# A change to a kernel

A Trainium2 kernel in Tile. Each change is traced through the code before it is run; then its result is given, and at the end why.

## The inputs

From the reference program:

~~~python
D_MODEL = 2048
BATCH = 1
SEQ = 256
DEPTH = 1
NSA_HEADS = 8
NSA_GROUPS = 2
NSA_HPG = NSA_HEADS // NSA_GROUPS
NSA_HD = 128
CMP_LEN = 32
CMP_STRIDE = 16
CMP_HID = 256
SLC_LEN = 64
SLC_TOPK = 16
WINDOW = 512
Q_BLOCK = 128
ML_HEADS = 4
ML_DQK = 128
ML_DV = 256
ML_CHUNK = 64
ML_CONV = 4
D_FF = 5632
FFN_CONV = 3
ALPHA = (2 * DEPTH) ** 0.25
BETA = (8 * DEPTH) ** -0.25
LN_EPS = 1e-5
NEG_INF = -1e30
IN_SIZES = (NSA_HEADS * NSA_HD, 3 * 2 * NSA_GROUPS * NSA_HD, 3 * NSA_HEADS,
            2 * ML_HEADS * ML_DQK, ML_HEADS * ML_DV, 2 * ML_HEADS, ML_HEADS * ML_DV, 2 * D_MODEL)
IN_COLS = (NSA_HEADS * NSA_HD + 3 * 2 * NSA_GROUPS * NSA_HD + 3 * NSA_HEADS
           + 2 * ML_HEADS * ML_DQK + ML_HEADS * ML_DV + 2 * ML_HEADS + ML_HEADS * ML_DV + 2 * D_MODEL)
kernel_name = "nsa_mlstm_convffn_hybrid"
_drawn_inputs = setup_inputs
def setup_inputs(seed: int = 0) -> dict:
    key = jax.random.key(seed)
    ks = jax.random.split(key, 24)
    def nrm(k, shape, scale):
        return jax.random.normal(k, shape, jnp.float32) * scale
    d = D_MODEL
    ml_qk_w = 2 * ML_HEADS * ML_DQK
    f_bias = jnp.linspace(3.0, 6.0, ML_HEADS)[None, :] + nrm(ks[9], (DEPTH, ML_HEADS), 0.1)
    i_bias = nrm(ks[10], (DEPTH, ML_HEADS), 0.1)
    return {
        "x": nrm(ks[0], (BATCH, SEQ, d), 1.0),
        "c": nrm(ks[1], (BATCH, d), 1.0),
        "w_ada": nrm(ks[2], (DEPTH, d, 6 * d), d ** -0.5),
        "b_ada": nrm(ks[3], (DEPTH, 6 * d), 0.01),
        "w_in": nrm(ks[4], (DEPTH, d, IN_COLS), d ** -0.5),
        "cmp_pe": nrm(ks[5], (DEPTH, 2, CMP_LEN, NSA_HD), 0.02),
        "cmp_w1": nrm(ks[6], (DEPTH, 2, CMP_LEN * NSA_HD, CMP_HID), (CMP_LEN * NSA_HD) ** -0.5),
        "cmp_w2": nrm(ks[7], (DEPTH, 2, CMP_HID, NSA_HD), CMP_HID ** -0.5),
        "ml_conv_w": nrm(ks[8], (DEPTH, ML_CONV, ml_qk_w), ML_CONV ** -0.5),
        "ml_conv_b": nrm(ks[11], (DEPTH, ml_qk_w), 0.01),
        "ml_gate_b": jnp.concatenate([i_bias, f_bias], axis=-1),
        "ml_norm_g": 1.0 + nrm(ks[12], (DEPTH, ML_HEADS * ML_DV), 0.02),
        "w_br_nsa": nrm(ks[13], (DEPTH, NSA_HEADS * NSA_HD, d), (NSA_HEADS * NSA_HD) ** -0.5),
        "w_br_ml": nrm(ks[14], (DEPTH, ML_HEADS * ML_DV, d), (ML_HEADS * ML_DV) ** -0.5),
        "w_o": nrm(ks[15], (DEPTH, d, d), BETA * d ** -0.5),
        "w_up": nrm(ks[16], (DEPTH, d, 2 * D_FF), d ** -0.5),
        "ffn_conv_w": nrm(ks[17], (DEPTH, FFN_CONV, D_FF), FFN_CONV ** -0.5),
        "ffn_conv_b": nrm(ks[18], (DEPTH, D_FF), 0.01),
        "w_down": nrm(ks[19], (DEPTH, D_FF, d), BETA * D_FF ** -0.5),
        "ln_g": 1.0 + nrm(ks[20], (DEPTH, 2, d), 0.02),
        "ln_b": nrm(ks[21], (DEPTH, 2, d), 0.01),
    }
def setup_inputs(seed=0):
    import zlib
    import numpy as np
    out = dict(_drawn_inputs(seed))
    spreads = {}
    factors = {'b_ada': 6.782,
     'cmp_pe': 198.59,
     'ml_conv_b': 23.334,
     'ml_norm_g': 92.963,
     'ffn_conv_b': 22.893,
     'ln_b': 3.865}
    for name, (base, spread) in spreads.items():
        noise = np.random.default_rng([zlib.crc32(name.encode()), seed]).standard_normal(out[name].shape)
        drawn = base * np.exp(spread * noise) if base else spread * noise
        out[name] = __import__('jax').numpy.asarray(drawn.astype(out[name].dtype))
    for name, factor in factors.items():
        out[name] = (out[name] * factor).astype(out[name].dtype)
    return out
~~~

## The kernel

This version passes the check below. Parts that the changes do not touch are left out, as marked.

~~~python
from contextlib import ExitStack
import concourse.bass as bass
import concourse.tile as tile
from concourse import mybir
from concourse._compat import with_exitstack
F32 = mybir.dt.float32
F32R = mybir.dt.float32r
AF = mybir.ActivationFunctionType
ALU = mybir.AluOpType
AX = mybir.AxisListType
PSUM = bass.MemoryType.PSUM
P = 128
S = 256
D = 2048
KD = D // P
H, G, HPG, HD = 8, 2, 4, 128
NCMP = 15
CMP_LEN, CMP_STRIDE = 32, 16
MH, MDV = 4, 256
DFF = 5632
KF = DFF // P
ALPHA = 2 ** 0.25
EPS = 1e-5
NEG = -1e30
# ... lines 25 to 34 stand in the diff
    nc = tc.nc
    dbg = dbg or {}
    def dump(name, ap):
        if name in dbg:
            nc.sync.dma_start(dbg[name], ap)
    p0 = ctx.enter_context(tc.tile_pool(name="p0", bufs=1))
    wp = ctx.enter_context(tc.tile_pool(name="wp", bufs=1))
    psm = ctx.enter_context(tc.tile_pool(name="psm", bufs=4, space=PSUM))
    psa = ctx.enter_context(tc.tile_pool(name="psa", bufs=4, space=PSUM))
    cst = p0.tile([P, C_N], F32, name="cst")
    prm = p0.tile([P, R_N], F32, name="prm")
    nc.sync.dma_start(prm, d["prm"])
    nc.sync.dma_start(cst, d["cst"])
# ... lines 48 to 53 stand in the diff
    def t2(shape, name, dt=F32):
        return p0.tile(shape, dt, name=name, tag="t2", bufs=7)
    def bank(pool, name, dt=F32):
# ... lines 57 to 73 stand in the diff
        mm(ps, a, xt[:, k, 1, :], False, False)
        mm(ps, b, xt[:, k, 0, :], False, stop)
    def mm_a(ps, xt, k, t, wh, wl, start, stop):
        xh, xl = xt[:, k, 0, t * P:(t + 1) * P], xt[:, k, 1, t * P:(t + 1) * P]
        mm(ps, xh, wh, start, False)
        mm(ps, xh, wl, False, False)
        mm(ps, xl, wh, False, stop)
    def rstd(var, out_ap, n, nm):
# ... lines 82 to 90 left out
    cs = p0.tile([P, KD], F32, name="cs")
    nc.scalar.activation(cs, prm[:, R_C:R_C + KD], AF.Silu)
    modc = p0.tile([P, 6, KD], F32, name="modc")
    def ada_partial(u):
        acc = [p0.tile([P, 512], F32, name="acc%d" % i, tag="acc%d" % i) for i in range(2)]
        for i in range(8):
            t = load(d["w_ada"][u * 8 + i])
            for j in range(2):
                sc = cs[:, 2 * i + j:2 * i + j + 1]
                w = t[:, j * 512:(j + 1) * 512]
                if i == 0:
                    nc.vector.tensor_scalar(acc[j], w, sc, None, op0=ALU.mult)
                else:
                    nc.vector.scalar_tensor_tensor(acc[j], w, sc, acc[j], op0=ALU.mult, op1=ALU.add)
# ... lines 105 to 119 stand in the diff
                                 prm[:, R_BADA + c0:R_BADA + c0 + 2])
        nc.vector.tensor_scalar(modc[:, m_sc, 2 * p:2 * p + 2], modc[:, m_sc, 2 * p:2 * p + 2],
                                1.0, None, op0=ALU.add)
        yield
    def ada_rows(u, dst, col, c):
        for r in ada_partial(u):
            if r is None:
                yield
        acc = r
        bt = t2([P, 512], "badar")
        nc.sync.dma_start(bt, d["b_ada"][0:1, col:col + 512].to_broadcast([P, 512]))
        ps = bank(psa, "ps_adar")
        for j in range(2):
            mm(ps, ones, acc[j], j == 0, j == 1)
        nc.vector.tensor_add(dst[:, c * 512:(c + 1) * 512], ps, bt)
        yield
    def run_all(g):
        for _ in g:
            pass
# ... lines 139 to 146 stand in the diff
                self.credit -= 1
                try:
                    next(self.q[0])
                except StopIteration:
                    self.q.pop(0)
                    self.credit += 1
        def drain(self):
            while self.q:
                run_all(self.q.pop(0))
            self.credit = 0.0
    tk = Ticker()
    gst = ExitStack()
    pg = gst.enter_context(tc.tile_pool(name="pg", bufs=1))
    hT = p0.tile([P, KD, 2, S], F32R, name="hT", tag="hT")
# ... lines 161 to 172 stand in the diff
        rstd(mv[:, 1:2], mv[:, 2:3], 1, nm)
# ... lines 174 to 181 stand in the diff
            for t in range(2):
# ... lines 183 to 197 stand in the diff
    identr = pa.tile([P, P], F32R, name="identr")
    maskr = pa.tile([P, P], F32R, name="maskr")
    nc.vector.tensor_copy(identr, ident)
    nc.vector.tensor_copy(maskr, msk)
# ... lines 202 to 209 stand in the diff
        if i < 4:
            return KT[:, i - 2].rearrange("p t w k -> p w t k"), "kt"
        if i < 8:
# ... lines 213 to 228 stand in the diff
                    ps = bank(psm, "ps_b")
                for k in range(kn):
                    mm_b(ps[:, (b % 2) * S:(b % 2 + 1) * S], wh, wl, bb * kn + k, hT, k0 + k,
                         k == 0, k == kn - 1)
                if b % 2 == 1:
                    dst, kind = dest_b(b // 2)
                    src = (ps.rearrange("p (w t k) -> p w t k", w=2, t=2) if kind
                           else ps.rearrange("p (a b) -> p a b", a=2))
                    if gi == 0:
# ... lines 238 to 248 stand in the diff
                        mm_a(pss[t][:, :AW], hT, k, t, wh[:, i * AW:(i + 1) * AW],
                             wl[:, i * AW:(i + 1) * AW], k == k0, k == k0 + kn - 1)
            for t in range(2):
                dst = projA[:, t, c * AW:(c + 1) * AW]
                if gi == 0:
# ... lines 254 to 338 stand in the diff
    gb = pa.tile([P, 8], F32, name="gb")
    nc.sync.dma_start(gb, d["ml_gate_b"][0:1, :].to_broadcast([P, 8]))
    gif = pa.tile([P, 2, 8], F32, name="gif")
    nc.vector.tensor_tensor(gif, projA[:, :, A_IF:A_IF + 8], gb[:, None, :].to_broadcast([P, 2, 8]),
                            op=ALU.add)
    sm = pa.tile([P, 8, 2, 4], F32, name="sm")
    lf, mn, fc, uc, mc, em, den, rr = [sm[:, i] for i in range(8)]
# ... lines 346 to 348 left out
    nc.scalar.activation(lf, lf, AF.Ln, bias=1.0)
    nc.vector.tensor_sub(lf, mn, lf)
    ps = bank(psa, "ps_F")
    mm(ps[:, 0:4], upper, lf[:, 0, :], True, True)
    mm(ps[:, 4:8], ones, lf[:, 0, :], True, False)
    mm(ps[:, 4:8], upper, lf[:, 1, :], False, True)
    nc.vector.tensor_copy(fc, ps[:, :8].rearrange("p (a b) -> p a b", a=2))
    nc.vector.tensor_sub(uc, gif[:, :, 0:4], fc)
    ps = bank(psa, "ps_uT")
    for t in range(2):
# ... lines 359 to 365 stand in the diff
        nc.tensor.transpose(ps[:, t * 4:(t + 1) * 4], mT[:, t * P:(t + 1) * P], ident[:4, :4])
# ... lines 367 to 373 stand in the diff
        for h in range(H):
            mm(ps[:, (t * H + h) * 16:(t * H + h + 1) * 16], accQ[:, h, t * P:(t + 1) * P],
               kcT[:, h // HPG, :], True, True)
    cadd = cst[:, C_CADD:C_CADD + 32].rearrange("p (t n) -> p t n", t=2)
    c01 = cst[:, C_C01:C_C01 + 32].rearrange("p (t n) -> p t n", t=2)
    nc.vector.tensor_tensor(Pc, ps[:, :256].rearrange("p (t h n) -> p t h n", t=2, h=H),
                            cadd[:, :, None, :].to_broadcast([P, 2, H, 16]), op=ALU.add)
    Pf = Pc.rearrange("p t h n -> p (t h) n")
    nc.vector.tensor_reduce(sc8[:, 0, :], Pf, axis=AX.X, op=ALU.max)
    nc.vector.tensor_tensor(Pf, Pf, sc8[:, 0, :, None].to_broadcast([P, 16, 16]), op=ALU.subtract)
    nc.scalar.activation(Pf, Pf, AF.Exp, scale=SCALE)
# ... lines 385 to 395 left out
    def nsa_probs(g, t):
        Pt = []
        l8 = pa.tile([P, 4, 2], F32, name="l8", tag="l8", bufs=2)
        nm = pa.tile([P, 4, 2], F32, name="nm", tag="nm", bufs=2)
        mr = maskr[:, None, :]
        for b in range(2 if t == 0 else 4):
# ... lines 402 to 421 left out
            if t == 0:
                for i in range(2):
                    for w in range(2):
                        nc.scalar.activation(pt[:, i, w, :], src[:, i, w, :], AF.Exp,
                                             bias=nm[:, 2 * b + i, w:w + 1], scale=SCALE,
                                             accum_out=l8[:, 2 * b + i, w:w + 1])
            else:
                for w in range(2):
                    nc.scalar.activation(pt[:, :, w, :], src[:, :, w, :], AF.Exp,
                                         bias=nm[:, b, w:w + 1], scale=SCALE,
# ... lines 432 to 441 left out
    def nsa_out(g, t, Pt):
        psy = bank(psa, "ps_y")
        first = True
        for tt in range(t + 1):
            for w in range(2):
# ... lines 447 to 454 left out
                first = False
        ps = bank(psa, "ps_cT")
        for hh in range(HPG):
            nc.tensor.transpose(ps[:16, hh * P:(hh + 1) * P], Pc[:, t, g * HPG + hh, :], ident)
        pT = t2([P, 512], "pT")
        evac(pT[:16], ps[:16])
        mm(psy, vcm[:, g, :], pT[:16], False, True)
        src = psy.rearrange("p (h k) -> p h k", h=HPG)
# ... lines 463 to 472 stand in the diff
        for c0, cn, t0 in ((0, 256, 0), (256, 128, 128)):
            mm(ps[:, c0:c0 + cn], ident[0:4, h:h + 1].to_broadcast([4, P]), nT4[:, t0:t0 + cn], True, False)
            mm(ps[:, c0:c0 + P], maskr, identr, False, True)
        W = t2([P, 384], "W%d" % h)
# ... lines 477 to 484 stand in the diff
        pn = bank(psa, "ps_n")
        pd = bank(psa, "ps_d")
        v = lambda t: projA[:, t, A_MV + h * MDV:A_MV + (h + 1) * MDV]
        mm(pn[:, 0:256], W[:, 0:P], v(0), True, True)
        mm(pn[:, 256:512], W[:, P:2 * P], v(0), True, False)
        mm(pn[:, 256:512], W[:, 2 * P:3 * P], v(1), False, True)
        mm(pd[:, 0:1], W[:, 0:P], ones[:, 0:1], True, True)
        mm(pd[:, 1:2], W[:, P:2 * P], ones[:, 0:1], True, False)
# ... lines 493 to 514 left out
    def ml_out(h):
        ps = bank(psa, "ps_yT")
        for c in range(2):
            for t in range(2):
                nc.tensor.transpose(ps[:, (2 * c + t) * P:(2 * c + t + 1) * P],
                                    num[:, h, t, c * P:(c + 1) * P], ident)
        src = ps.rearrange("p (c s) -> p c s", c=2)
        hi = y_mlT[:, 2 * h:2 * h + 2, 0, :]
        nc.scalar.copy(hi, src)
        nc.vector.tensor_sub(y_mlT[:, 2 * h:2 * h + 2, 1, :], src, hi)
    Ws = []
    for h in range(MH):
# ... lines 527 to 532 stand in the diff
    ml_norm()
# ... lines 534 to 539 stand in the diff
                for h in range(2 * g, 2 * g + 2):
                    ml_out(h)
    fill(NG0)
    dump("y_nsaT", y_nsaT.bitcast(F32))
    dump("y_mlT", y_mlT.bitcast(F32))
    ast.close()
# ... lines 546 to 553 stand in the diff
        if j < NG0:
# ... lines 555 to 616 stand in the diff
    for c in range(4):
        n2 = pm.tile([P, 2, 512], F32, name="n2", tag="n2", bufs=2)
        for t in range(2):
            nc.scalar.activation(n2[:, t, :], xz[:, t, c * 512:(c + 1) * 512], AF.Identity,
                                 bias=mv2[t][:, 1:2], scale=mv2[t][:, 2:3])
        for pp in range(2):
            ps = bank(psa, "ps_n2")
            for i in range(2):
                for t in range(2):
# ... lines 626 to 673 stand in the diff
    return a.transpose(3, 0, 2, 1, 4)
def _pack_a(w, cw):
    import numpy as np
    K, N = w.shape
    a = w.reshape(K // (2 * P), 2, P, N // cw, cw).transpose(3, 0, 2, 1, 4)
    return np.ascontiguousarray(a).reshape(N // cw * (K // (2 * P)), P, 2 * cw)
def pack(inputs):
# ... lines 681 to 685 left out
    i = np.arange(P)
    c[:, C_ID:C_ID + P] = np.eye(P)
    c[:, C_U:C_U + P] = i[:, None] <= i[None, :]
    c[:, C_ONE:C_ONE + P] = 1.0
    c[:, C_MASK:C_MASK + P] = np.where(i[None, :] > i[:, None], NEG, 0.0)
    n = np.arange(16)
    for t in range(2):
# ... lines 693 to 698 stand in the diff
    q[:, R_BADA:R_BADA + 96] = f["b_ada"][0].reshape(96, P).T
    q[:, R_CW:R_CW + 32] = f["ml_conv_w"][0].reshape(4, 8, P).transpose(2, 1, 0).reshape(P, 32)
    q[:, R_CB:R_CB + 8] = f["ml_conv_b"][0].reshape(8, P).T
    q[:, R_FW:R_FW + 3 * KF] = f["ffn_conv_w"][0].reshape(3, KF, P).transpose(2, 1, 0).reshape(P, 3 * KF)
    q[:, R_FB:R_FB + KF] = f["ffn_conv_b"][0].reshape(KF, P).T
    q[:, R_PE:R_PE + 64] = f["cmp_pe"][0].transpose(2, 0, 1).reshape(P, 64)
    r["prm"] = q
# ... lines 706 to 723 left out
    kv = lambda br, k, g: w[:, 1024 + ((br * 2 + k) * 2 + g) * P:1024 + ((br * 2 + k) * 2 + g + 1) * P]
# ... lines 725 to 730 left out
    for prs in GROUPS:
        rows = slice(prs[0] * 2 * P, (prs[-1] + 1) * 2 * P)
        kn = 2 * len(prs)
        nb = 8 // kn
        a = _pack_b(bc[rows], kn).reshape(NBLK // nb, nb, P, kn * P)
        tb.append(a.transpose(0, 2, 1, 3).reshape(NBLK // nb, P, 1024))
        ta.append(_pack_a(ac[rows], AW))
    r["w_in_b"] = np.concatenate(tb)
    r["w_in_a"] = np.concatenate(ta)
    mg = np.stack([_pack_b(w[:, 5664:7712], 8), _pack_b(w[:, 7712:], 8)], 1)
# ... lines 741 to 752 stand in the diff
    import numpy as _np
    import concourse.bacc as _bacc
    import concourse.tile as _tile
    from concourse import mybir as _mybir
    from concourse.bass_utils import run_bass_kernel_spmd as _run
    nc = _bacc.Bacc("TRN2", target_bir_lowering=False, num_devices=1)
# ... lines 759 to 768 left out
~~~

## The check

Each version is built for the chip and then run in the instruction-level simulator with its race detector on. The run must end, and the outputs must be finite and agree with the reference within bounds. A version can fail by a data race, a semaphore race, a deadlock, NaN or inf, wrong values, a read of memory that it has not written, or a refusal by the build. The simulator fills memory that was never written with NaN and refuses most reads of bytes that still belong to an earlier tile. Tile gives a tile its slot at its first write; tiles of one tag take their slots in the order in which the code first writes them, while other ready work may be reordered; a deadlock over slots is found when the kernel is built.

## Change 1, to the kernel above

~~~diff
--- before.py
+++ after.py
@@ -25,10 +25,14 @@
 SCALE = HD ** -0.5
 GROUPS = [[0], [1], [2, 3], [4, 5], [6, 7]]
 NBLK = 24
+NDOWN = 3 * 11 + 2 * 6
+WB = (5, 4, 4)
+NG0 = 6
+PE_UNITS = (0, 2, 4, 6)
 ACOLS = 2592
 AW = 432
 A_IF, A_V, A_MV, A_MO = 24, 32, 544, 1568
-C_ID, C_U, C_ONE, C_MASK, C_CADD, C_C01, C_N = 0, 128, 256, 384, 512, 544, 576
+C_ID, C_U, C_ONE, C_MASK, C_CADD, C_C01, C_SEL, C_N = 0, 128, 256, 384, 512, 544, 576, 608
 (R_C, R_BADA, R_CW, R_CB, R_FW, R_FB, R_PE, R_N) = (0, 16, 112, 144, 152, 284, 328, 392)
 @with_exitstack
 def build(ctx: ExitStack, tc: tile.TileContext, d, out, dbg=None):
@@ -48,6 +52,8 @@
     ident = cst[:, C_ID:C_ID + P]
     upper = cst[:, C_U:C_U + P]
     ones = cst[:, C_ONE:C_ONE + P]
+    sel4 = cst[:, C_SEL:C_SEL + 32]
+    qsel = cst[:, C_SEL:C_SEL + 1]
     msk = cst[:, C_MASK:C_MASK + P]
     def mm(o, lhsT, rhs, start, stop):
         nc.tensor.matmul(o, lhsT, rhs, start=start, stop=stop)
@@ -57,17 +63,23 @@
         return pool.tile([P, 512], dt, name=name, tag="b")
     def load(src):
         n = src.shape[-1]
-        t = wp.tile([P, 1024], F32, name="w", tag="w", bufs=4)
+        t = wp.tile([P, 1024], F32, name="w", tag="w", bufs=WB[0])
         nc.sync.dma_start(t[:, :n], src)
         return t
     def load_split(src):
         n = src.shape[-1]
         t = load(src)
-        wh = wp.tile([P, 1024], F32R, name="wh", tag="wh", bufs=3)
-        wl = wp.tile([P, 1024], F32R, name="wl", tag="wl", bufs=3)
+        wh = wp.tile([P, 1024], F32R, name="wh", tag="wh", bufs=WB[1])
+        wl = wp.tile([P, 1024], F32R, name="wl", tag="wl", bufs=WB[2])
         nc.scalar.copy(wh[:, :n], t[:, :n])
         nc.vector.tensor_sub(wl[:, :n], t[:, :n], wh[:, :n])
         return wh, wl
+    def split_into(t, hi, lo):
+        nc.scalar.copy(hi, t)
+        nc.vector.tensor_sub(lo, t, hi)
+    def mm_c(ps, wh, wl, i, xt, k, start, stop):
+        mm(ps, wh[:, i * P:(i + 1) * P], xt[:, k].rearrange("p a b -> p (a b)"), start, False)
+        mm(ps[:, 0:S], wl[:, i * P:(i + 1) * P], xt[:, k, 0, :], False, stop)
     def mm_b(ps, wh, wl, i, xt, k, start, stop):
         a, b = wh[:, i * P:(i + 1) * P], wl[:, i * P:(i + 1) * P]
         mm(ps, a, xt[:, k, 0, :], start, False)
@@ -105,15 +117,33 @@
             if i < 7:
                 yield
         yield acc
+    def ada_pe(u):
+        ps = bank(psa, "ps_adp")
+        for i in range(8):
+            t = load(d["w_ada"][u * 8 + i])
+            for j in range(2):
+                k = 2 * i + j
+                q = 32 * (k % 4)
+                mm(ps[q:q + 32, :], cs[:, k:k + 1].to_broadcast([P, 32]), t[:, j * 512:(j + 1) * 512],
+                   k < 4, k >= 12)
+            if i < 7:
+                yield
+        acc = t2([P, 512], "adp")
+        nc.scalar.copy(acc, ps)
+        yield acc
     def ada_cols(u, m_sh, m_sc, p):
-        for r in ada_partial(u):
+        pe = u in PE_UNITS
+        for r in (ada_pe if pe else ada_partial)(u):
             if r is None:
                 yield
         acc = r
         ps = bank(psa, "ps_ada")
         for b in range(4):
-            for j in range(2):
-                mm(ps[:, b:b + 1], acc[j][:, b * P:(b + 1) * P], ones[:, 0:1], j == 0, j == 1)
+            if pe:
+                mm(ps[:, b:b + 1], acc[:, b * P:(b + 1) * P], qsel, True, True)
+            else:
+                for j in range(2):
+                    mm(ps[:, b:b + 1], acc[j][:, b * P:(b + 1) * P], ones[:, 0:1], j == 0, j == 1)
         for i, m in ((0, m_sh), (1, m_sc)):
             c0 = m * KD + 2 * p
             nc.vector.tensor_add(modc[:, m, 2 * p:2 * p + 2], ps[:, 2 * i:2 * i + 2],
@@ -139,8 +169,8 @@
     class Ticker:
         def __init__(self):
             self.q, self.credit = [], 0.0
-        def add(self, g):
-            self.q.append(g)
+        def add(self, g, front=False):
+            self.q.insert(0 if front else len(self.q), g)
         def tick(self, n):
             self.credit += n
             while self.credit >= 1 and self.q:
@@ -161,12 +191,18 @@
     nT = pg.tile([P, KD, S], F32, name="nT", tag="u16")
     xt = p0.tile([P, 2, D], F32, name="xt", tag="t16")
     for t in range(2):
-        nc.sync.dma_start(xt[:, t, :], d["x"][t * P:(t + 1) * P, :])
+        for c in (0, 1024):
+            nc.sync.dma_start(xt[:, t, c:c + 1024], d["x"][t * P:(t + 1) * P, c:c + 1024])
+    first_units = [(p, ada_cols(p, 0, 1, p)) for p in GROUPS[0]]
+    for _, g_ in first_units:
+        run_all(g_)
     def ln_stats(src, nm):
         st = p0.tile([P, 4, 6], F32, name="st_" + nm, tag="st", bufs=2)
         for c in range(4):
             nc.vector.bn_stats(st[:, c, :], src[:, c * 512:(c + 1) * 512])
         return ln_aggr(st, nm)
+    def nmr(mv):
+        nc.vector.tensor_scalar(mv[:, 1:2], mv[:, 0:1], mv[:, 2:3], -1.0, op0=ALU.mult, op1=ALU.mult)
     def ln_aggr(st, nm):
         mv = p0.tile([P, 3], F32, name="mv_" + nm, tag="mv", bufs=4)
         nc.vector.bn_aggr(mv[:, 0:2], st)
@@ -174,8 +210,10 @@
         return mv
     for t in range(2):
         mv = ln_stats(xt[:, t, :], "x%d" % t)
-        nc.vector.tensor_scalar(xt[:, t, :], xt[:, t, :], mv[:, 0:1], mv[:, 2:3],
-                                op0=ALU.subtract, op1=ALU.mult)
+        nmr(mv)
+        for c in range(0, D, 512):
+            nc.scalar.activation(xt[:, t, c:c + 512], xt[:, t, c:c + 512], AF.Identity,
+                                 bias=mv[:, 1:2], scale=mv[:, 2:3])
     for p in range(8):
         ps = bank(psa, "ps_nT")
         for i in range(2):
@@ -183,15 +221,18 @@
                 nc.tensor.transpose(ps[:, (2 * i + t) * P:(2 * i + t + 1) * P],
                                     xt[:, t, (2 * p + i) * P:(2 * p + i + 1) * P], ident)
         nc.scalar.copy(nT[:, 2 * p:2 * p + 2, :], ps.rearrange("p (a b) -> p a b", a=2))
-    def modulate(dst, src_of, m_sh, m_sc, p, nm):
+    def modulate(dst, src_of, m_sh, m_sc, p, act):
         tmp = t2([P, 2, S], "hm")
         for i in range(2):
             k = 2 * p + i
-            nc.vector.tensor_scalar(tmp[:, i, :], src_of(i), modc[:, m_sc, k:k + 1],
-                                    modc[:, m_sh, k:k + 1], op0=ALU.mult, op1=ALU.add)
+            if i == 0 and not act:
+                nc.vector.tensor_scalar(tmp[:, i, :], src_of(i), modc[:, m_sc, k:k + 1],
+                                        modc[:, m_sh, k:k + 1], op0=ALU.mult, op1=ALU.add)
+            else:
+                nc.scalar.activation(tmp[:, i, :], src_of(i), AF.Identity, bias=modc[:, m_sh, k:k + 1],
+                                     scale=modc[:, m_sc, k:k + 1])
         nc.scalar.copy(dst[:, 2 * p:2 * p + 2, 0, :], tmp)
         nc.vector.tensor_sub(dst[:, 2 * p:2 * p + 2, 1, :], tmp, dst[:, 2 * p:2 * p + 2, 0, :])
-    NG0 = 8
     gates0 = pg.tile([P, NG0, 512], F32, name="gates0")
     ast = ExitStack()
     pa = ast.enter_context(tc.tile_pool(name="pa", bufs=1))
@@ -202,8 +243,61 @@
     accC = pa.tile([P, 4, S], F32, name="accC", tag="c4")
     KT = pa.tile([P, G, 2, 2, P], F32, name="KT")
     accQ = pa.tile([P, H, S], F32, name="accQ")
-    accM = pa.tile([P, 8, S], F32, name="accM", tag="m8", bufs=2)
+    accM = pa.tile([P, 8, S], F32, name="accM", tag="m8")
     projA = pa.tile([P, 2, ACOLS], F32, name="projA")
+    def conv():
+        for b in range(8):
+            cw = lambda j: prm[:, R_CW + 4 * b + j:R_CW + 4 * b + j + 1]
+            y = t2([P, S], "cvt")
+            nc.scalar.activation(y, accM[:, b, :], AF.Identity, bias=prm[:, R_CB + b:R_CB + b + 1],
+                                 scale=cw(3))
+            for j in (2, 1, 0):
+                sh = 3 - j
+                nc.vector.scalar_tensor_tensor(y[:, sh:], accM[:, b, :S - sh], cw(j), y[:, sh:],
+                                               op0=ALU.mult, op1=ALU.add)
+            nc.scalar.activation(accM[:, b, :], y, AF.Silu)
+    kcT = pa.tile([P, 2, 16], F32, name="kcT")
+    vcm = pa.tile([16, 2, P], F32, name="vcm")
+    def compress():
+        gTs = []
+        w2t = pa.tile([P, 2, 2, P], F32, name="w2t")
+        nc.sync.dma_start(w2t, d["cmp_w2"].rearrange("p (a b c) -> p a b c", a=2, b=2))
+        for kv in range(2):
+            xe = pa.tile([P, 32, 2, 16], F32, name="xe", tag="xe")
+            nc.vector.memset(xe, 0.0)
+            ch = accC[:, 2 * kv:2 * kv + 2, :].rearrange("p g (n q) -> p q g n", q=16)
+            for a in range(2):
+                pe = prm[:, R_PE + 32 * kv + 16 * a:R_PE + 32 * kv + 16 * a + 16]
+                for g in range(2):
+                    nc.vector.tensor_tensor(xe[:, 16 * a:16 * a + 16, g, 0:NCMP],
+                                            ch[:, :, g, a:a + NCMP],
+                                            pe[:, :, None].to_broadcast([P, 16, NCMP]), op=ALU.add)
+            ps = bank(psa, "ps_hid")
+            for i in range(8):
+                t = load(d["cmp_w1"][kv * 8 + i])
+                for l in range(4):
+                    mm(ps[32 * l:32 * l + 32, :256],
+                       xe[:, 4 * i + l, :, :].rearrange("p g n -> p (g n)"),
+                       t[:, l * 256:(l + 1) * 256], i == 0, i == 7)
+                yield
+            hp = t2([P, 256], "hp")
+            nc.vector.tensor_copy(hp, ps[:, :256])
+            ps = bank(psa, "ps_hs")
+            for ho in range(2):
+                mm(ps[:, ho * 32:(ho + 1) * 32], hp[:, ho * P:(ho + 1) * P], sel4, True, True)
+            gt = pa.tile([P, 2, 32], F32, name="gT%d" % kv)
+            nc.scalar.activation(gt, ps[:, :64].rearrange("p (a b) -> p a b", a=2), AF.Gelu_apprx_tanh)
+            gTs.append(gt)
+        ps = bank(psa, "ps_kc")
+        for ho in range(2):
+            mm(ps[:, :32], w2t[:, 0, ho, :], gTs[0][:, ho, :], ho == 0, ho == 1)
+        nc.vector.tensor_copy(kcT, ps[:, :32].rearrange("p (a b) -> p a b", a=2))
+        ps = bank(psa, "ps_vc")
+        for g in range(2):
+            for ho in range(2):
+                mm(ps[:16, g * P:(g + 1) * P], gTs[1][:, ho, g * 16:(g + 1) * 16], w2t[:, 1, ho, :],
+                   ho == 0, ho == 1)
+        nc.vector.tensor_copy(vcm, ps[:16, :2 * P].rearrange("p (a b) -> p a b", a=2))
     def dest_b(i):
         if i < 2:
             return accC[:, 2 * i:2 * i + 2, :], None
@@ -213,16 +307,26 @@
             return accQ[:, 2 * i - 8:2 * i - 6, :], None
         return accM[:, 2 * i - 16:2 * i - 14, :], None
     tb = ta = 0
+    def ada_mod(p):
+        if p not in GROUPS[0]:
+            yield from ada_cols(p, 0, 1, p)
+        modulate(hT, lambda i: nT[:, 2 * p + i, :], 0, 1, p, True)
+        yield
+    for p in GROUPS[0]:
+        run_all(ada_mod(p))
     for gi, prs in enumerate(GROUPS):
-        for p in prs:
-            run_all(ada_cols(p, 0, 1, p))
-            modulate(hT, lambda i: nT[:, 2 * p + i, :], 0, 1, p, "h%d" % p)
+        nxt = GROUPS[gi + 1] if gi + 1 < len(GROUPS) else []
+        if nxt:
+            for p in nxt:
+                tk.add(ada_mod(p))
+        rate = 8.8 * len(nxt) / (12 * len(prs)) if nxt else 0.9
         kn = 2 * len(prs)
         k0 = 2 * prs[0]
         nb = 8 // kn
         for b0 in range(0, NBLK, nb):
             wh, wl = load_split(d["w_in_b"][tb])
             tb += 1
+            tk.tick(rate)
             for bb in range(nb):
                 b = b0 + bb
                 if b % 2 == 0:
@@ -238,11 +342,18 @@
                         nc.scalar.copy(dst, src)
                     else:
                         nc.vector.tensor_add(dst, src, dst)
+                    if not nxt and b == 3:
+                        tk.add(compress())
+                        for p in range(8):
+                            tk.add(ada_cols(12 + p, 3, 4, p))
+                    if not nxt and b == NBLK - 1:
+                        conv()
         for c in range(6):
             pss = [bank(psm, "ps_a%d" % t) for t in range(2)]
             for pi in range(len(prs)):
                 wh, wl = load_split(d["w_in_a"][ta])
                 ta += 1
+                tk.tick(rate)
                 for i in range(2):
                     k = k0 + 2 * pi + i
                     for t in range(2):
@@ -254,85 +365,45 @@
                     nc.scalar.copy(dst, pss[t][:, :AW])
                 else:
                     nc.vector.tensor_add(dst, pss[t][:, :AW], dst)
+        if nxt:
+            tk.drain()
     dump("hT", hT.bitcast(F32))
     dump("accC", accC)
     dump("accQ", accQ)
     dump("projA", projA)
-    for p in range(8):
-        tk.add(ada_cols(12 + p, 3, 4, p))
+    def wide(w, i0, kt, xt, rate, nm):
+        r = []
+        for b in range(2):
+            ps = bank(psm, "ps_" + nm)
+            for hf in range(kt):
+                wh, wl = load_split(w[i0 + b * kt + hf])
+                for k in range(8):
+                    mm_c(ps, wh, wl, k, xt[b], hf * 8 + k, hf == 0 and k == 0,
+                         hf == kt - 1 and k == 7)
+                tk.tick(rate)
+            r.append(ps)
+        return r
+    def narrow(dst, pss):
+        for b, ps in enumerate(pss):
+            nc.scalar.copy(dst[:, b * S:(b + 1) * S], ps[:, S:])
+            nc.vector.tensor_add(dst[:, b * S:(b + 1) * S], ps[:, :S], dst[:, b * S:(b + 1) * S])
     def merge_pair(j, dst, rate):
-        ps = bank(psm, "ps_mg")
-        for b in range(2):
-            for hf in range(2):
-                wh, wl = load_split(d["w_mg"][j * 4 + b * 2 + hf])
-                for k in range(8):
-                    mm_b(ps[:, b * S:(b + 1) * S], wh, wl, k, hT, hf * 8 + k,
-                         hf == 0 and k == 0, hf == 1 and k == 7)
-                tk.tick(rate)
-        return ps
+        narrow(dst, wide(d["w_mg"], j * 4, 2, (hT, hT), rate, "mg"))
     fill_state = [0]
     def fill(n):
         for _ in range(n):
             j = fill_state[0]
             if j < NG0:
-                nc.scalar.copy(gates0[:, j, :], merge_pair(j, None, 0.9))
+                merge_pair(j, gates0[:, j, :], 1.1)
                 fill_state[0] += 1
     y_nsaT = pg.tile([P, H, 2, S], F32R, name="y_nsaT", tag="u16")
     y_mlT = p0.tile([P, 8, 2, S], F32R, name="y_mlT", tag="t16")
-    cv = pa.tile([P, 8, S], F32, name="cv", tag="m8", bufs=2)
-    for b in range(8):
-        cw = lambda j: prm[:, R_CW + 4 * b + j:R_CW + 4 * b + j + 1]
-        nc.scalar.activation(cv[:, b, :], accM[:, b, :], AF.Identity,
-                             bias=prm[:, R_CB + b:R_CB + b + 1], scale=cw(3))
-        for j in (2, 1, 0):
-            sh = 3 - j
-            nc.vector.scalar_tensor_tensor(cv[:, b, sh:], accM[:, b, :S - sh], cw(j), cv[:, b, sh:],
-                                           op0=ALU.mult, op1=ALU.add)
-    gTs = []
-    w2t = t2([P, 2, 2, P], "w2t")
-    nc.sync.dma_start(w2t, d["cmp_w2"].rearrange("p (a b c) -> p a b c", a=2, b=2))
-    for kv in range(2):
-        xe = pa.tile([P, 32, 2, 16], F32, name="xe", tag="xe")
-        nc.vector.memset(xe, 0.0)
-        ch = accC[:, 2 * kv:2 * kv + 2, :].rearrange("p g (n q) -> p q g n", q=16)
-        for a in range(2):
-            pe = prm[:, R_PE + 32 * kv + 16 * a:R_PE + 32 * kv + 16 * a + 16]
-            for g in range(2):
-                nc.vector.tensor_tensor(xe[:, 16 * a:16 * a + 16, g, 0:NCMP], ch[:, :, g, a:a + NCMP],
-                                        pe[:, :, None].to_broadcast([P, 16, NCMP]), op=ALU.add)
-        ps = bank(psa, "ps_hid")
-        for ho in range(2):
-            for i in range(4):
-                t = load(d["cmp_w1"][kv * 8 + ho * 4 + i])
-                for l in range(8):
-                    mm(ps[:, ho * 32:(ho + 1) * 32], t[:, l * P:(l + 1) * P],
-                       xe[:, 8 * i + l, :, :].rearrange("p g n -> p (g n)"),
-                       i == 0 and l == 0, i == 3 and l == 7)
-        gt = pa.tile([P, 2, 32], F32, name="gT%d" % kv)
-        nc.scalar.activation(gt, ps[:, :64].rearrange("p (a b) -> p a b", a=2), AF.Gelu_apprx_tanh)
-        gTs.append(gt)
-        fill(1)
-    nc.scalar.activation(cv, cv, AF.Silu)
-    dump("cv", cv)
-    kcT = pa.tile([P, 2, 16], F32, name="kcT")
-    vcm = pa.tile([16, 2, P], F32, name="vcm")
-    ps = bank(psa, "ps_kc")
-    for ho in range(2):
-        mm(ps[:, :32], w2t[:, 0, ho, :], gTs[0][:, ho, :], ho == 0, ho == 1)
-    nc.vector.tensor_copy(kcT, ps[:, :32].rearrange("p (a b) -> p a b", a=2))
-    ps = bank(psa, "ps_vc")
-    for g in range(2):
-        for ho in range(2):
-            mm(ps[:16, g * P:(g + 1) * P], gTs[1][:, ho, g * 16:(g + 1) * 16], w2t[:, 1, ho, :],
-               ho == 0, ho == 1)
-    nc.vector.tensor_copy(vcm, ps[:16, :2 * P].rearrange("p (a b) -> p a b", a=2))
-    dump("kcT", kcT)
-    dump("vcm", vcm)
+    misc = pa.tile([P, 4, S], F32, name="misc", tag="c4")
     gsig = pa.tile([P, 2, 24], F32, name="gsig")
     nc.scalar.activation(gsig, projA[:, :, 0:24], AF.Sigmoid)
     so = projA[:, :, A_MO:A_MO + 1024]
     nc.scalar.activation(so, so, AF.Sigmoid)
-    ngr = pa.tile([P, 1024], F32, name="ngr", tag="c4")
+    ngr = pa.tile([P, 1024], F32, name="ngr", tag="xe")
     nc.sync.dma_start(ngr, d["ml_norm_g"][0:1, :].to_broadcast([P, 1024]))
     for t in range(2):
         nc.vector.tensor_mul(so[:, t, :], so[:, t, :], ngr)
@@ -359,7 +430,7 @@
         nc.tensor.transpose(ps[:4, t * P:(t + 1) * P], uc[:, t, :], ident)
     uT = t2([4, S], "uT")
     nc.vector.tensor_copy(uT, ps[:4, :S])
-    mT = pa.tile([4, S], F32, name="mT")
+    mT = misc[0:4, 0, :]
     nc.vector.tensor_tensor_scan(mT, uT, uT, 0.0, op0=ALU.max, op1=ALU.max)
     ps = bank(psa, "ps_mc")
     for t in range(2):
@@ -367,7 +438,7 @@
     nc.vector.tensor_add(mc, fc, ps[:, :8].rearrange("p (a b) -> p a b", a=2))
     nc.scalar.activation(em, mc, AF.Exp, scale=-1.0)
     dump("mc", mc)
-    Pc = pa.tile([P, 2, H, 16], F32, name="Pc")
+    Pc = misc[:, 2, :].rearrange("p (t h n) -> p t h n", t=2, h=H)
     sc8 = pa.tile([P, 3, 16], F32, name="sc8")
     ps = bank(psa, "ps_sc")
     for t in range(2):
@@ -463,10 +534,9 @@
         hi = y_nsaT[:, g * HPG:(g + 1) * HPG, 0, t * P:(t + 1) * P]
         nc.scalar.copy(hi, src)
         nc.vector.tensor_sub(y_nsaT[:, g * HPG:(g + 1) * HPG, 1, t * P:(t + 1) * P], src, hi)
-    num = pa.tile([P, MH, 2, MDV], F32, name="num", tag="m8", bufs=2)
     stm = pa.tile([P, MH, 2, 6], F32, name="stm")
     mvm = pa.tile([P, MH, 2, 2], F32, name="mvm")
-    nT4 = pa.tile([4, S], F32, name="nT4")
+    nT4 = misc[0:4, 1, :]
     nc.vector.tensor_scalar(nT4, mT, -1.0, None, op0=ALU.mult)
     def ml_weights(h):
         ps = bank(psa, "ps_w")
@@ -477,8 +547,8 @@
         nc.scalar.activation(W[:, :256], ps[:, :256], AF.Exp, bias=uc[:, 0, h:h + 1])
         nc.scalar.activation(W[:, 256:384], ps[:, 256:384], AF.Exp, bias=uc[:, 1, h:h + 1])
         ps = bank(psa, "ps_S")
-        mm(ps[:, 0:256], cv[:, 4 + h, 0:P], cv[:, h, :], True, True)
-        mm(ps[:, 256:384], cv[:, 4 + h, P:S], cv[:, h, P:S], True, True)
+        mm(ps[:, 0:256], accM[:, 4 + h, 0:P], accM[:, h, :], True, True)
+        mm(ps[:, 256:384], accM[:, 4 + h, P:S], accM[:, h, P:S], True, True)
         nc.vector.scalar_tensor_tensor(W, ps[:, :384], SCALE, W, op0=ALU.mult, op1=ALU.mult)
         return W
     def ml_num(h, W):
@@ -527,6 +597,7 @@
         Ws.append(ml_weights(h))
         if h == 1:
             fill(1)
+    num = pa.tile([P, MH, 2, MDV], F32, name="num", tag="m8")
     for h in range(MH):
         ml_num(h, Ws[h])
     fill(1)
@@ -534,6 +605,7 @@
     for g in range(G):
         for t in range(2):
             Pt = nsa_probs(g, t)
+            tk.tick(1)
             fill(1)
             nsa_out(g, t, Pt)
             if t == 0:
@@ -546,8 +618,8 @@
     mst = ExitStack()
     pm = mst.enter_context(tc.tile_pool(name="pm", bufs=1))
     g1 = pm.tile([P, D], F32, name="g1")
-    for c in range(4):
-        tk.add(ada_rows(8 + c, g1, 2 * D + c * 512, c))
+    for c in (3, 2, 1, 0):
+        tk.add(ada_rows(8 + c, g1, 2 * D + c * 512, c), True)
     mgT = pm.tile([P, KD, 2, S], F32R, name="mgT")
     nc.scalar.activation(gates0, gates0, AF.Sigmoid)
     for j in range(KD):
@@ -555,62 +627,105 @@
             gt = gates0[:, j, :]
         else:
             gt = t2([P, 512], "gt")
-            nc.scalar.activation(gt, merge_pair(j, None, 0.75), AF.Sigmoid)
-        ps = bank(psm, "ps_br")
-        for b, y in ((0, y_nsaT), (1, y_mlT)):
-            wh, wl = load_split(d["w_br"][j * 2 + b])
-            for k in range(8):
-                mm_b(ps[:, b * S:(b + 1) * S], wh, wl, k, y, k, k == 0, k == 7)
-            tk.tick(0.75)
+            merge_pair(j, gt, 0.65)
+            nc.scalar.activation(gt, gt, AF.Sigmoid)
         tmp = t2([P, 512], "mt")
-        nc.vector.tensor_mul(tmp, ps, gt)
+        narrow(tmp, wide(d["w_br"], j * 2, 1, (y_nsaT, y_mlT), 0.65, "br"))
+        nc.vector.tensor_mul(tmp, tmp, gt)
         nc.vector.tensor_add(tmp[:, :S], tmp[:, :S], tmp[:, S:])
         nc.scalar.copy(mgT[:, j, 0, :], tmp[:, :S])
         nc.vector.tensor_sub(mgT[:, j, 1, :], tmp[:, :S], mgT[:, j, 0, :])
     dump("mgT", mgT.bitcast(F32))
     xz = p0.tile([P, 2, D], F32, name="xz", tag="t16")
-    for t in range(2):
-        nc.sync.dma_start(xz[:, t, :], d["x"][t * P:(t + 1) * P, :])
     lnr = pg.tile([P, 2, D], F32, name="lnr", tag="u16")
-    nc.sync.dma_start(lnr[:, 0, :], d["ln_g"][0:1, :].to_broadcast([P, D]))
-    nc.sync.dma_start(lnr[:, 1, :], d["ln_b"][0:1, :].to_broadcast([P, D]))
-    def proj_rows(xT, kn, w, grow, st, rate, nm):
-        for c in range(4):
+    def load_x():
+        for t in range(2):
+            nc.sync.dma_start(xz[:, t, :], d["x"][t * P:(t + 1) * P, :])
+    def load_ln(dst, i):
+        nc.sync.dma_start(dst[:, 0, :], d["ln_g"][i:i + 1, :].to_broadcast([P, D]))
+        nc.sync.dma_start(dst[:, 1, :], d["ln_b"][i:i + 1, :].to_broadcast([P, D]))
+    def residual(ps, t, c0, cn, grow, first, st):
+        tmp = t2([P, 512], "zt")[:, :cn]
+        z = xz[:, t, c0:c0 + cn]
+        nc.vector.tensor_mul(tmp, ps[:, :cn], grow[:, c0:c0 + cn])
+        if first:
+            nc.vector.scalar_tensor_tensor(z, z, ALPHA, tmp, op0=ALU.mult, op1=ALU.add)
+        else:
+            nc.vector.tensor_add(z, z, tmp)
+        if st is not None:
+            for c in range(c0, c0 + cn, 256):
+                nc.vector.bn_stats(st[t][:, c // 256, :], xz[:, t, c:c + 256])
+    def proj_rows(xT, kn, w, base, grow, first, st, hold, rate, nm, hooks=()):
+        n = 0
+        hooks = dict(hooks)
+        for c in range(3):
             pss = [bank(psm, "ps_%s%d" % (nm, t)) for t in range(2)]
             for i in range(kn // 2):
-                wh, wl = load_split(w[c * (kn // 2) + i])
+                wh, wl = load_split(w[base + n])
+                n += 1
                 for j in range(2):
                     k = 2 * i + j
                     for t in range(2):
                         mm_a(pss[t], xT, k, t, wh[:, j * 512:(j + 1) * 512],
                              wl[:, j * 512:(j + 1) * 512], k == 0, k == kn - 1)
                 tk.tick(rate)
-            if c == 3:
-                tk.drain()
+                if n in hooks:
+                    hooks[n]()
             for t in range(2):
-                cs_ = slice(c * 512, (c + 1) * 512)
-                tmp = t2([P, 512], "zt")
-                nc.vector.tensor_mul(tmp, pss[t], grow[:, cs_])
-                nc.vector.scalar_tensor_tensor(xz[:, t, cs_], xz[:, t, cs_], ALPHA, tmp,
-                                               op0=ALU.mult, op1=ALU.add)
-                nc.vector.bn_stats(st[t][:, c, :], xz[:, t, cs_])
+                residual(pss[t], t, c * 512, 512, grow, first, st)
+        for c in range(2):
+            c0 = 1536 + 256 * c
+            pss = [bank(psm, "ps_%s%d" % (nm, t)) for t in range(2)]
+            held = []
+            for k0 in range(0, kn, 4):
+                m = min(4, kn - k0)
+                if hold and c == 1:
+                    t_ = load(w[base + n])
+                    wh, wl = hold(k0, m)
+                    v = t_[:, :m * 256].rearrange("p (k n) -> p k n", k=m)
+                    split_into(v, wh, wl)
+                else:
+                    wh, wl = load_split(w[base + n])
+                    wh, wl = (x[:, :m * 256].rearrange("p (k n) -> p k n", k=m) for x in (wh, wl))
+                n += 1
+                tk.tick(rate)
+                if hold and c == 1:
+                    held.append((k0, m, wh, wl))
+                for j in range(m):
+                    k = k0 + j
+                    for t in range(1 if hold and c == 1 else 2):
+                        mm_a(pss[t][:, :256], xT, k, t, wh[:, j], wl[:, j], k == 0, k == kn - 1)
+            if hold and c == 1:
+                residual(pss[0], 0, c0, 256, grow, first, st)
+                for k0, m, wh, wl in held:
+                    for j in range(m):
+                        k = k0 + j
+                        mm_a(pss[1][:, :256], xT, k, 1, wh[:, j], wl[:, j], k == 0, k == kn - 1)
+                yield
+                residual(pss[1], 1, c0, 256, grow, first, st)
+            else:
+                for t in range(2):
+                    residual(pss[t], t, c0, 256, grow, first, st)
+        yield
     def affine(mv, t, c, lg, lb):
         z = xz[:, t, c * 512:(c + 1) * 512]
         nc.vector.scalar_tensor_tensor(z, z, mv[:, 0:1], lg[:, c * 512:(c + 1) * 512],
                                        op0=ALU.subtract, op1=ALU.mult)
         nc.vector.scalar_tensor_tensor(z, z, mv[:, 2:3], lb[:, c * 512:(c + 1) * 512],
                                        op0=ALU.mult, op1=ALU.add)
-    st = [p0.tile([P, 4, 6], F32, name="st1_%d" % t) for t in range(2)]
-    proj_rows(mgT, KD, d["w_o"], g1, st, 0.75, "o")
+    st = [p0.tile([P, 8, 6], F32, name="st1_%d" % t) for t in range(2)]
+    hold1 = p0.tile([P, KD, 2, 256], F32R, name="hold1", tag="hT")
     mv2 = []
-    for t in range(2):
+    for t, _ in enumerate(proj_rows(
+            mgT, KD, d["w_o"], 0, g1, True, st, lambda k, m: (hold1[:, k:k + m, 0], hold1[:, k:k + m, 1]),
+            0.5, "o", ((4, load_x), (12, lambda: load_ln(lnr, 0)), (22, tk.drain)))):
         mv = ln_aggr(st[t], "z%d" % t)
         st2 = p0.tile([P, 4, 6], F32, name="st2_%d" % t)
         for c in range(4):
             affine(mv, t, c, lnr[:, 0, :], lnr[:, 1, :])
             nc.vector.bn_stats(st2[:, c, :], xz[:, t, c * 512:(c + 1) * 512])
         m = ln_aggr(st2, "n%d" % t)
-        nc.vector.tensor_scalar(m[:, 1:2], m[:, 0:1], m[:, 2:3], -1.0, op0=ALU.mult, op1=ALU.mult)
+        nmr(m)
         mv2.append(m)
     dump("x1", xz)
     h2T = p0.tile([P, KD, 2, S], F32R, name="h2T", tag="hT")
@@ -626,48 +741,62 @@
                     b = 2 * pp + i
                     nc.tensor.transpose(ps[:, (2 * i + t) * P:(2 * i + t + 1) * P],
                                         n2[:, t, b * P:(b + 1) * P], ident)
-            modulate(h2T, lambda i: ps[:, i * S:(i + 1) * S], 3, 4, 2 * c + pp, "g%d%d" % (c, pp))
+            modulate(h2T, lambda i: ps[:, i * S:(i + 1) * S], 3, 4, 2 * c + pp, False)
     dump("h2T", h2T.bitcast(F32))
     mst.close()
     gst.close()
     pf = ctx.enter_context(tc.tile_pool(name="pf", bufs=1))
-    uTt = pf.tile([P, KF, 2, S], F32R, name="uTt")
+    KH = KF // 2
+    uTt = pf.tile([P, KH, 2, S], F32R, name="uTt")
     g2 = pf.tile([P, D], F32, name="g2")
+    lnr2 = pf.tile([P, 2, D], F32, name="lnr2")
+    hold2 = pf.tile([P, KH - KD, 2, 256], F32R, name="hold2")
     for c in range(4):
         tk.add(ada_rows(20 + c, g2, 5 * D + c * 512, c))
-    for j in range(KF):
-        ps = bank(psm, "ps_up")
-        for b in range(2):
-            for hf in range(2):
-                wh, wl = load_split(d["w_up"][j * 4 + b * 2 + hf])
-                for k in range(8):
-                    mm_b(ps[:, b * S:(b + 1) * S], wh, wl, k, h2T, hf * 8 + k,
-                         hf == 0 and k == 0, hf == 1 and k == 7)
-                tk.tick(0.25)
+    def up(j):
+        ag = t2([P, 512], "ag")
+        narrow(ag, wide(d["w_up"], j * 4, 2, (h2T, h2T), 0.4, "up"))
         fw = lambda i: prm[:, R_FW + 3 * j + i:R_FW + 3 * j + i + 1]
         av = t2([P, S], "av")
-        nc.scalar.activation(av, ps[:, :S], AF.Identity, bias=prm[:, R_FB + j:R_FB + j + 1], scale=fw(2))
+        nc.scalar.activation(av, ag[:, :S], AF.Identity, bias=prm[:, R_FB + j:R_FB + j + 1], scale=fw(2))
         for i in (1, 0):
             sh = 2 - i
-            nc.vector.scalar_tensor_tensor(av[:, sh:], ps[:, :S - sh], fw(i), av[:, sh:],
+            nc.vector.scalar_tensor_tensor(av[:, sh:], ag[:, :S - sh], fw(i), av[:, sh:],
                                            op0=ALU.mult, op1=ALU.add)
         nc.scalar.activation(av, av, AF.Silu)
-        nc.vector.tensor_mul(av, av, ps[:, S:])
-        nc.scalar.copy(uTt[:, j, 0, :], av)
-        nc.vector.tensor_sub(uTt[:, j, 1, :], av, uTt[:, j, 0, :])
+        nc.vector.tensor_mul(av, av, ag[:, S:])
+        u = uTt[:, j % KH]
+        nc.scalar.copy(u[:, 0, :], av)
+        nc.vector.tensor_sub(u[:, 1, :], av, u[:, 0, :])
+    for j in range(KH):
+        up(j)
     tk.drain()
-    dump("uTt", uTt.bitcast(F32))
-    lnr2 = p0.tile([P, 2, D], F32, name="lnr2", tag="hT")
-    nc.sync.dma_start(lnr2[:, 0, :], d["ln_g"][1:2, :].to_broadcast([P, D]))
-    nc.sync.dma_start(lnr2[:, 1, :], d["ln_b"][1:2, :].to_broadcast([P, D]))
-    st3 = [p0.tile([P, 4, 6], F32, name="st3_%d" % t) for t in range(2)]
-    proj_rows(uTt, KF, d["w_down"], g2, st3, 0, "d")
-    for t in range(2):
+    load_ln(lnr2, 1)
+    for _ in proj_rows(uTt, KH, d["w_down"], 0, g2, True, None, None, 0, "d"):
+        pass
+    for j in range(KH, KF):
+        up(j)
+    st3 = [p0.tile([P, 8, 6], F32, name="st3_%d" % t) for t in range(2)]
+    hold3 = p0.tile([P, KD, 2, 256], F32R, name="hold3", tag="hT")
+    def hold(k, m):
+        h = hold3[:, k:k + m] if k < KD else hold2[:, k - KD:k - KD + m]
+        return h[:, :, 0], h[:, :, 1]
+    for t, _ in enumerate(proj_rows(uTt, KH, d["w_down"], NDOWN, g2, False, st3, hold, 0, "d")):
         mv = ln_aggr(st3[t], "o%d" % t)
         for c in range(4):
             affine(mv, t, c, lnr2[:, 0, :], lnr2[:, 1, :])
             nc.sync.dma_start(out[t * P:(t + 1) * P, c * 512:(c + 1) * 512],
                               xz[:, t, c * 512:(c + 1) * 512])
+def _pack_rows(w):
+    import numpy as np
+    K = w.shape[0]
+    r = [_pack_a(w[:, :1536], 512)]
+    kp = -(-K // 512) * 512
+    t = np.zeros((kp, 512), w.dtype)
+    t[:K] = w[:, 1536:]
+    t = t.reshape(kp // 512, 4, P, 2, 256).transpose(3, 0, 2, 1, 4)
+    r.append(np.ascontiguousarray(t).reshape(-1, P, 1024))
+    return np.concatenate(r)
 def _pack_b(w, kn):
     K, N = w.shape
     a = w.reshape(K // (P * kn), kn, P, N // P, P)
@@ -693,6 +822,7 @@
         ok = (CMP_STRIDE * n[None, :] + CMP_LEN - 1 <= (t * P + i)[:, None]) & (n[None, :] < NCMP)
         c[:, C_CADD + 16 * t:C_CADD + 16 * t + 16] = np.where(ok, 0.0, NEG)
         c[:, C_C01 + 16 * t:C_C01 + 16 * t + 16] = ok
+    c[:, C_SEL:C_SEL + 32] = (i % 32)[:, None] == np.arange(32)[None, :]
     r["cst"] = c
     q = np.zeros((P, R_N), np.float32)
     q[:, R_C:R_C + KD] = f["c"][0].reshape(KD, P).T
@@ -741,12 +871,13 @@
     r["w_mg"] = mg.reshape(64, P, 1024)
     br = np.stack([_pack_b(f["w_br_nsa"][0], 8)[:, 0], _pack_b(f["w_br_ml"][0], 8)[:, 0]], 1)
     r["w_br"] = br.reshape(32, P, 1024)
-    r["w_o"] = _pack_a(f["w_o"][0], 512)
+    r["w_o"] = _pack_rows(f["w_o"][0])
     up = f["w_up"][0]
     r["w_up"] = np.stack([_pack_b(up[:, :DFF], 8), _pack_b(up[:, DFF:], 8)], 1).reshape(KF * 4, P, 1024)
-    r["w_down"] = _pack_a(f["w_down"][0], 512)
-    w1 = f["cmp_w1"][0].reshape(2, 4, 8, P, 2, P)
-    r["cmp_w1"] = w1.transpose(0, 4, 1, 3, 2, 5).reshape(16, P, 1024)
+    dn = f["w_down"][0]
+    r["w_down"] = np.concatenate([_pack_rows(dn[:DFF // 2]), _pack_rows(dn[DFF // 2:])])
+    w1 = f["cmp_w1"][0].reshape(2, 8, 4, P, 256)
+    r["cmp_w1"] = w1.transpose(0, 1, 3, 2, 4).reshape(16, P, 1024)
     r["cmp_w2"] = f["cmp_w2"][0].reshape(2, 2, P, P).transpose(2, 0, 1, 3).reshape(P, 512)
     return {k: np.ascontiguousarray(v) for k, v in r.items()}
 def kernel(**inputs):
~~~

### Trace

1. Hunks in order.
- Constants: `WB = (5, 4, 4)`, `NG0 = 6`, `PE_UNITS`, and `C_SEL` widening `cst` to 608.
- `load`/`load_split`: tag "w" has 5 slots, "wh" and "wl" 4 each. New `mm_c`.
- `ada_pe`: a psa bank in four quadrants, one t2 tile. `ada_cols` chooses by unit.
- `Ticker.add(g, front)`: front insertion.
- LN of x moves to ScalarE; `modulate` may use ScalarE.
- `conv` is in place in `accM`; `compress` is a ticked generator; group modulation is ticked.
- `wide`/`narrow` replace the `mm_b` pairs. `misc` takes tag "c4", `ngr` takes "xe", `num` takes "m8".
- `g1` rows are queued at the front. `proj_rows` becomes a generator with held weights. Up/down run in two halves. Packing follows.

2. `ada_pe`. Index `k = 2*i+j`, `q = 32*(k%4)`. k=0..3 start, one per quadrant; k=12..15 stop. The Trainium skill (PSUM) says a first matmul clears bits over its bank × written quadrants, so the four groups stay apart. `acc` holds four partial sums, each repeated on 32 partitions. `qsel` is 1 where i%32==0, so the later matmul adds partitions 0, 32, 64, 96: the right total. Closed by `c[:, C_SEL:C_SEL + 32] = (i % 32)[:, None] == ...`.

3. `mm_c`. The 512-column product gives wh·xh | wh·xl; the second adds wl·xh to columns 0..255. `narrow` adds the halves, giving the same three terms as `mm_b`. Only the left half receives stop. The PSUM page gives `last_mm` no effect, so values are right.

4. `compress`. Each l writes quadrant 32l with lhsT [128,32] and rhs [128,256], start at i=0, stop at i=7. Row 32l+(g,n) holds the partial of offset 4i+l. `sel4` sums the quadrants and transposes: hp[:, ho] gives [128,32]. The packing (2, 8, 4, P, 256) agrees with 4i+l. It is added at b==3, after `accC` blocks 0..3 take their last addition. Closed.

5. `conv`. `y` is formed from all of `accM[:, b]` before `accM[:, b]` is overwritten; it is called at b==23 after the last add. `num` takes "m8" after all four `ml_weights` have read `accM`. Closed.

6. Space. wp grows by 3·4096 = 12288; gates0 falls 4096, the second m8 slot 8192, and mT, nT4, Pc 3072; w2t adds 2048. The attention phase therefore shrinks. In the last phase: p0 known tiles cst 2432, prm 1568, t2 14336, hT 32768, t16 16384, acc 4096, modc 384, others about 1300: about 73270. wp is 53248. pf is 45056+8192+16384+12288 = 81920. It fits, as far as the printed tiles show.

7. `Ticker` with front insertion. Question: is the interrupted generator in the middle of something holding single slots? `ada_partial` allocates `acc0`, `acc1` in `p0` (`bufs=1`) with no bufs override. So the point reached in the queue when `tk.add(ada_rows(8 + c, ...), True)` runs has to be counted.

8. Count. `tk.drain()` at the end of gi=3 sets credit to 0. In gi=4, rate 0.9: 24/nb = 12 "b" loads and 6·2 = 12 "a" loads, 24 ticks = 21.6. Ticks at b0=0 and b0=2 find an empty queue, but credit is kept (1.8). StopIteration returns its credit, so one credit is one yield. `if nxt: tk.drain()` does not run here.

9. Continue. Every `merge_pair` in `fill` ticks 2·2 times at 1.1 = 4.4. Fills: one at h==1, one after `ml_num`, four in the g,t loop: 6 = NG0, so `fill(NG0)` adds none. That is 26.4. `tk.tick(1)` runs four times: 4. Total 21.6+26.4+4 = 52.0, so 52 yields, or 51 by rounding.

10. Consumption. `compress` yields 8 per kv, 16. Each `ada_cols(12+p)` is non-PE, seven None yields plus one final: 8. 52−16 = 36 = 4·8+4. So unit 16 (p=4) has done i=0..3 and is suspended with `acc0`, `acc1` half accumulated; with 51 it has done i=0..2. Neither is a unit boundary. Omitted lines hold no visible tick; landing on a boundary would require four more or four fewer credits.

11. Front insertion in order 3,2,1,0 leaves rows 0,1,2,3, then unit 16. The first merge-loop tick with credit enters `ada_partial(8)`: new `acc0`/`acc1`, first write `tensor_scalar(acc[j], w, sc, ...)` at i=0. The slot belongs to unit 16's tile, whose remaining writes (i=4..7) and `ps_ada` matmuls come only after all four row units, 32 yields later. A slot is released only after all its accessors.

12. Can reordering save it? Unit 16's remaining updates need later `load` tiles of tag "w", first written in code order. Unit 8's i=0 tile is read by the blocked `tensor_scalar`, and i=1..4 by updates behind it. Those five keep all `WB[0]` = 5 slots, so later loads cannot be written, among them unit 16's i=4. Cycle: new acc waits for old acc, old acc for a "w" slot, "w" slots for new acc. In the old code `add` appended, so unit 16 finished first; only front insertion creates this.

13. Does anything drain between? After `fill(NG0)` come dumps, `ast.close()`, `pm`, `g1`, then the adds. No drain. The next is hook 22 in `proj_rows`, and it also runs the queue in that order.

14. Remaining places. The merge loop gives 6·1.3+10·3.9 = 46.8 credits, above the 32 of the rows, so `g1` is coded before its reads. `load_x` at n=4 precedes the first residual at n=8, and `load_ln` precedes `affine`. `hold1` takes "hT" after the merge reads, `h2T` after `hold1`. `hold3` takes "hT" after the last `up`. For KH=22, hold2 holds k=16..21: six entries. Per half 33 + 2·6 = 45 = NDOWN blocks. These close.

15. The one fault is a slot cycle on acc0/acc1 and "w". It is fixed by program order and met when the kernel is built, before any value is computed. The forecast is a deadlock; the residual doubt is a hidden tick that shifts the boundary.

Verdict before the run: it deadlocks (chance of passing: 8 in 100).

### Result

The version deadlocked.

~~~text
DeadlockException: Deadlock detected!
Tile xz_6680 (needed by I-6767, InstDMACopy from kernel.py::643) is waiting for a slot of tag 't16' of pool 'p0' (bufs=1); all of that tag's slots are held by y_mlT_3334.
Tile lnr_6681 (needed by I-6953, InstDMACopy from kernel.py::645) is waiting for a slot of tag 'u16' of pool 'pg' (bufs=1); all of that tag's slots are held by y_nsaT_3333.
Tile acc0_4643 (needed by I-4647, InstTensorScalarPtr from kernel.py::114) is waiting for a slot of tag 'acc0' (without tag= or offset=, a tile's tag is its name) of pool 'p0' (bufs=1); all of that tag's slots are held by acc0_4479.
Tile acc1_4644 (needed by I-4648, InstTensorScalarPtr from kernel.py::114) is waiting for a slot of tag 'acc1' (without tag= or offset=, a tile's tag is its name) of pool 'p0' (bufs=1); all of that tag's slots are held by acc1_4480.
Tile w_4840 (needed by I-4841, InstDMACopy from kernel.py::67) is waiting for a slot of tag 'w' (without tag= or offset=, a tile's tag is its name) of pool 'wp' (bufs=5); all of that tag's slots are held by w_4645, w_4704, w_4740, w_4799, w_4826.
If the tiles on a line above must be live at the same time, raise bufs= for their tag or give some of them another tag.
  line 896, in kernel: with _tile.TileContext(nc) as tc:
~~~

## Trying a fix

Steps 7 to 13 found this. acc0_4643 and acc1_4644 are the first writes of unit 8, from ada_rows; acc0_4479 and acc1_4480 belong to suspended unit 16; w_4645 to w_4826 are the five "w" slots. A repair can leave the started generator at the head of the queue.

~~~diff
--- before.py
+++ after.py
@@ -171,5 +171,5 @@
             self.q, self.credit = [], 0.0
         def add(self, g, front=False):
-            self.q.insert(0 if front else len(self.q), g)
+            self.q.insert(1 if front else len(self.q), g)
         def tick(self, n):
             self.credit += n
~~~

Only q[0] can have started, so insertion at 1 lets unit 16 release acc0 and acc1 before unit 8; rows 8 to 11 still precede units 17 to 19. The merge loop's 46.8 credits cover 4 or 5 yields of unit 16 plus 32 row yields, so g1 is complete before residual reads it. Waits of xz and lnr should go with the cycle. The last phase's space is about 208440 of about 212,800. Chance of passing: 86 in 100.

The patched version passed the check.

The pass confirms that order at the head of the queue was the fault and that the last phase's space fits; it does not isolate the change's other hunks, and nothing was run on a chip. The patch cures the fault for the check. Keeping the started generator at the head is one repair and not the only possible one: the message also names more slots for the tag or another tag, and neither was tried here. The patch gives up only strict front order: the rows of `g1` wait for the rest of unit 16, or for whatever generator stands first, started or not.

## Why change 1 failed

The deciding rule is that the tiles of one tag are first written in code order and that a slot frees only after all accesses to its tile. "The check" gives the first half, and step 11 applies the second. Before the change, `self.q.append(g)` protected the single accumulator slots: a newcomer could not pass a generator that had already started, so each `ada_partial` finished before the next one began.

On a chip. The build stops while the instructions are being ordered, so no program exists and nothing reaches a chip.

The trace in hindsight. Steps 10 to 12 decided the case and hold. Step 10 rested on no tick standing in the left-out lines, and the accumulator that the message lists as held settles that the suspended unit was not at a boundary. Either 51 or 52 yields gives the cycle; the spacing of the five "w" ids fits 52. The pass of the patched version supports the closures in steps 2 to 6 and 14.

To carry over. When a change puts work at the front of a queue of generators, count how far the present head has run and which single-slot tiles it holds; if it is suspended between two writes of an accumulator, and its remaining writes need slots that the newcomers' loads keep, newcomers that use the same tag must go behind it or have slots of their own.
